# A change to a kernel

A Trainium2 kernel in Tile. Each change is traced through the code before it is run; then its result is given, and at the end why.

## The inputs

From the reference program:

~~~python
D_MODEL = 1024
BATCH = 1
SEQ = 256
DEPTH = 2
D_FF = 2816
EPS = 1e-6
Q_BLOCK = 128
NEG_INF = -1e30
MLA_HEADS = 8
MLA_NOPE_DIM = 64
MLA_ROPE_DIM = 32
MLA_V_DIM = 64
MLA_Q_RANK = 256
MLA_KV_RANK = 128
ROPE_BASE = 10000.0
DIFF_HEADS = 8
DIFF_HEAD_DIM = 32
POOL_WINDOWS = (2, 4, 8, 16)
POOL_GROUP = 128
POOL_WIDTH = POOL_GROUP * len(POOL_WINDOWS)
N_BRANCH = 3
BRANCH_WIDTH = 512
DIFF_QK = DIFF_HEADS * 2 * DIFF_HEAD_DIM
DIFF_V = DIFF_HEADS * 2 * DIFF_HEAD_DIM
GATE_WIDTH = N_BRANCH * D_MODEL
IN_SPLITS = (MLA_Q_RANK, MLA_KV_RANK, MLA_ROPE_DIM, DIFF_QK, DIFF_QK, DIFF_V, POOL_WIDTH, GATE_WIDTH)
IN_WIDTH = sum(IN_SPLITS)
HEAD_DIM = 64
D_PLE = 256
ATTN_Q_HEADS = 8
ATTN_KV_HEADS = 2
ATTN_GROUP = ATTN_Q_HEADS // ATTN_KV_HEADS
WINDOW = 128
ROPE_THETA = 500000.0
ROPE_DIM = HEAD_DIM // 4
MLSTM_HEADS = 4
MLSTM_CHUNK = 64
MLSTM_CONV = 4
GATE_CAP = 15.0
RWKV_HEADS = 4
RWKV_W_RANK = 64
RWKV_A_RANK = 64
RWKV_G_RANK = 128
RWKV_GN_EPS = 64e-5
def setup_inputs(seed=0):
    out = dict(first_inputs(seed))
    for name, value in second_inputs(seed + 1).items():
        if name != "x":
            out[name + "_2"] = value
    return out
def setup_inputs(seed=0):
    import zlib
    import numpy as np
    out = dict(_drawn_inputs(seed))
    spreads = {}
    factors = {'ffn1_norm': 2.886,
     'mla_q_norm': 8.0,
     'mla_kv_norm': 7.595,
     'diff_subln': 3.265,
     'pool_b': 3.71,
     'ffn2_norm': 3.968,
     'attn_sinks_2': 4.088,
     'mlstm_i_bias_2': 64.0,
     'rwkv_k_k_2': 34.408,
     'rwkv_ln_b_2': 8.0,
     'ln_ffn2_post_2': 3.016,
     'ln_ple_pre_2': 4.111}
    for name, (base, spread) in spreads.items():
        noise = np.random.default_rng([zlib.crc32(name.encode()), seed]).standard_normal(out[name].shape)
        drawn = base * np.exp(spread * noise) if base else spread * noise
        out[name] = __import__('jax').numpy.asarray(drawn.astype(out[name].dtype))
    for name, factor in factors.items():
        out[name] = (out[name] * factor).astype(out[name].dtype)
    return out
~~~

## The kernel

This version passes the check below. Parts that the changes do not touch are left out, as marked.

~~~python
import math
from contextlib import ExitStack, contextmanager
import numpy as np
import concourse.bass as bass
from concourse import mybir
F32 = mybir.dt.float32
F32R = mybir.dt.float32r
I32 = mybir.dt.int32
BF16 = mybir.dt.bfloat16
BF16_NP = mybir.dt.np(BF16)
AF = mybir.ActivationFunctionType
ALU = mybir.AluOpType
AX = mybir.AxisListType
PSUM = bass.MemoryType.PSUM
P = 128
T = 256
D = 1024
DFF = 2816
DEPTH = 2
CH = 2048
NG = DFF // 256
NEG = -1e30
MAGIC = 1.5 * 2.0 ** 23
EPS = 1e-6
def _cols(v):
    v = np.asarray(v).reshape(-1)
    return np.ascontiguousarray(v.reshape(-1, P).T)
def _chunks(w, c):
    K, N = w.shape
    a = w.reshape(K // P, P, N // c, c).transpose(2, 1, 0, 3)
    return np.ascontiguousarray(a).reshape(N // c, P, (K // P) * c)
def _kchunks(w, nk):
    K, N = w.shape
    a = w.reshape(K // (P * nk), nk, P, N).transpose(0, 2, 1, 3)
    return np.ascontiguousarray(a).reshape(K // (P * nk), P, nk * N)
def _vec_names():
    out = []
    for l in range(DEPTH):
        out += [(f"a_ffn1_{l}", 8), (f"a_mix_{l}", 8), (f"a_qn_{l}", 2), (f"a_kvn_{l}", 1), (f"a_sub_{l}", 1),
                (f"a_pb_{l}", 4), (f"a_ps_{l}", 4), (f"a_ffn2_{l}", 8), (f"a_lam_{l}", 4)]
    out += [("a_fin", 8)]
    for l in range(DEPTH):
        out += [(f"b_{n}_{l}", 8) for n in ("f1i", "f1o", "mxi", "mxo", "f2i", "f2o", "pli", "plo", "mu")]
        out += [(f"b_{n}_{l}", 2) for n in ("w0", "a0", "kk", "ka", "rk", "lnw", "lnb", "mn")]
        out += [(f"b_cv_{l}", 16), (f"b_ib_{l}", 1), (f"b_fb_{l}", 1)]
    return out
def _const_names():
    return [("ident", 128), ("ones", 128), ("rot", 128),
            ("rot2", 128), ("icnt", 64), ("m4", 4), ("m2", 2), ("invf1", 1),
            ("invf2", 1)]
def _mask_names():
    return [("cz", 256), ("sw", 256), ("lz", 256), ("bd", 128), ("mk4", 512), ("mx1", 128), ("ms", 640), ("rst", 256)]
def _offsets(names):
    o, off = {}, 0
    for n, w in names:
        o[n] = (off, w)
        off += w
    return o, off
def layout(inp):
    a = {k: np.asarray(v) for k, v in inp.items()}
    d = {}
    d["xT"] = np.ascontiguousarray(a["x"][0].T.reshape(8, P, T).transpose(1, 0, 2))
    d["pos1"] = a["positions"].reshape(1, T)
    for f in (1, 2):
# ... lines 65 to 68 left out
    d["a_win_q"] = np.stack([_chunks(w[l][:, :256], 256)[0] for l in range(DEPTH)])
    d["a_win_kv"] = np.stack([_chunks(w[l][:, 256:416], 160)[0] for l in range(DEPTH)])
    d["a_win"] = np.stack([_chunks(w[l][:, 416:], 256) for l in range(DEPTH)])
    uq = a["mla_w_uq"].reshape(DEPTH, 256, 8, 96)
    uq = np.concatenate([uq[..., :64].reshape(DEPTH, 256, 512), uq[..., 64:].reshape(DEPTH, 256, 256)], axis=2)
    d["a_wuq"] = np.stack([_kchunks(uq[l], 2)[0] for l in range(DEPTH)])
    ukv = a["mla_w_ukv"].reshape(DEPTH, 128, 8, 128)
    d["a_wukv"] = np.ascontiguousarray(
        np.concatenate([ukv[..., :64].reshape(DEPTH, 128, 512), ukv[..., 64:].reshape(DEPTH, 128, 512)], axis=2))
    d["a_wpool"] = np.ascontiguousarray(a["pool_w"].transpose(0, 2, 1, 3)).reshape(DEPTH, P, 512)
    wb = a["w_branch"].reshape(DEPTH, 3, 4, P, 2, 512).transpose(0, 4, 1, 3, 2, 5)
    d["a_wbr"] = np.ascontiguousarray(wb).reshape(DEPTH, 6, P, CH)
    d["a_wout"] = np.stack([_chunks(a["w_out"][l], 256) for l in range(DEPTH)])
    b = {k[:-2]: x for k, x in a.items() if k.endswith("_2")}
    d["pos2"] = b["positions"].reshape(1, T)
    d["pT"] = np.ascontiguousarray(b["p"][:, 0].transpose(0, 2, 1).reshape(DEPTH, 2, P, T).transpose(0, 2, 1, 3))
    for f in (1, 2):
        w = b[f"w_ffn{f}_in"]
        d[f"b_wgate{f}"] = np.stack([_chunks(w[l][:, :DFF], 256) for l in range(DEPTH)])
        d[f"b_wup{f}"] = np.stack([_chunks(w[l][:, DFF:], 256) for l in range(DEPTH)])
        d[f"b_wdown{f}"] = np.stack([_kchunks(b[f"w_ffn{f}_out"][l], 2) for l in range(DEPTH)])
    w = b["w_in"]
    pair = [h for i in range(4) for h in (i, i + 4)]
    wq = w[:, :, :512].reshape(DEPTH, D, 8, 64)[:, :, pair].reshape(DEPTH, D, 512)
    d["b_win_aq"] = np.stack([_chunks(wq[l], 256) for l in range(DEPTH)])
    d["b_win_akv"] = np.stack([_chunks(w[l][:, 512:768], 256)[0] for l in range(DEPTH)])
    d["b_win_m"] = np.stack([_chunks(w[l][:, 768:1792], 256) for l in range(DEPTH)])
    wif = np.zeros((DEPTH, D, 64), np.float32)
    wif[:, :, 0:4] = w[:, :, 1792:1796]
    wif[:, :, 32:36] = w[:, :, 1796:1800]
    d["b_win_if"] = np.stack([_chunks(wif[l], 64)[0] for l in range(DEPTH)])
    d["b_win_r"] = np.stack([_chunks(w[l][:, 1800:], 256) for l in range(DEPTH)])
    z64 = np.zeros((DEPTH, 64, 256), np.float32)
    d["b_wrk"] = np.ascontiguousarray(np.concatenate(
        [np.concatenate([b["rwkv_w_up"], z64], axis=1), np.concatenate([z64, b["rwkv_a_up"]], axis=1),
         b["rwkv_g_up"]], axis=2))
    wo = b["w_out"]
    wo = np.concatenate([wo[:, :512].reshape(DEPTH, 8, 64, D)[:, pair].reshape(DEPTH, 512, D), wo[:, 512:]], axis=1)
    d["b_wout"] = np.stack([_kchunks(wo[l], 2) for l in range(DEPTH)])
    d["b_wpg"] = np.stack([_chunks(b["w_ple_gate"][l], 256) for l in range(DEPTH)])
    d["b_wpp"] = np.stack([_kchunks(b["w_ple_proj"][l], 2)[0] for l in range(DEPTH)])
    d["b_sink"] = np.ascontiguousarray(b["attn_sinks"][:, pair]).reshape(DEPTH, 1, 8)
    v = {}
    for l in range(DEPTH):
        for n, k in (("f1i", "ln_ffn1_pre"), ("f1o", "ln_ffn1_post"), ("mxi", "ln_mix_pre"), ("mxo", "ln_mix_post"),
                     ("f2i", "ln_ffn2_pre"), ("f2o", "ln_ffn2_post"), ("pli", "ln_ple_pre"), ("plo", "ln_ple_post"),
                     ("mu", "rwkv_mu"), ("w0", "rwkv_w0"), ("a0", "rwkv_a0"), ("kk", "rwkv_k_k"), ("ka", "rwkv_k_a"),
                     ("rk", "rwkv_r_k"), ("lnw", "rwkv_ln_w"), ("lnb", "rwkv_ln_b"), ("mn", "mlstm_norm")):
            v[f"b_{n}_{l}"] = _cols(b[k][l])
        v[f"b_cv_{l}"] = np.concatenate([_cols(b["mlstm_conv"][l][j]) for j in range(4)], axis=1)
        z124 = np.zeros((124, 1), np.float32)
        v[f"b_ib_{l}"] = np.concatenate([b["mlstm_i_bias"][l].reshape(4, 1), z124])
        v[f"b_fb_{l}"] = np.concatenate([b["mlstm_f_bias"][l].reshape(4, 1), z124])
        v[f"a_ffn1_{l}"] = _cols(a["ffn1_norm"][l])
        v[f"a_mix_{l}"] = _cols(a["mix_norm"][l])
        v[f"a_qn_{l}"] = _cols(a["mla_q_norm"][l])
        v[f"a_kvn_{l}"] = _cols(a["mla_kv_norm"][l])
        v[f"a_sub_{l}"] = np.concatenate([a["diff_subln"][l]] * 2).reshape(P, 1)
        v[f"a_pb_{l}"] = _cols(a["pool_b"][l])
        v[f"a_ps_{l}"] = _cols(a["pool_scale"][l])
        v[f"a_ffn2_{l}"] = _cols(a["ffn2_norm"][l])
        lam = np.stack([a["diff_lambda_q1"][l], a["diff_lambda_q2"][l],
                        a["diff_lambda_k1"][l], a["diff_lambda_k2"][l]], axis=1)
        v[f"a_lam_{l}"] = np.concatenate([lam, np.zeros((96, 4), np.float32)], axis=0)
    v["a_fin"] = _cols(a["final_norm"])
    d["vec"] = np.ascontiguousarray(np.concatenate([v[n] for n, _ in _vec_names()], axis=1))
    c = {}
    c["ident"] = np.eye(P)
    c["ones"] = np.ones((P, P))
    p = np.arange(P)
    rot = np.zeros((P, P))
    for m in range(P):
        if m % 32 < 16:
            rot[m + 16, m] = -1.0
        else:
            rot[m - 16, m] = 1.0
    c["rot"] = rot
    m = {}
    up = (p[None, :] > p[:, None]).astype(np.float32)
    zero = np.zeros((P, P))
    m["cz"] = np.concatenate([zero, up], axis=1)
    m["sw"] = np.concatenate([1 - up, up], axis=1)
    m["lz"] = np.concatenate([up.T, zero], axis=1)
    bd = (p[None, :] // 64 == p[:, None] // 64).astype(np.float32)
    m["bd"] = bd
    inc = up + np.eye(P)
    m["mk4"] = np.concatenate([up * bd, inc * bd, up * bd, inc * bd], axis=1)
    m["mx1"] = ((p[:, None] + 1 == p[None, :]) & (p[:, None] % 2 == 0)).astype(np.float32)
    ms = []
    for z in (2, 4, 8, 16, 32):
        r, q = p[:, None] // z, p[None, :] // z
        ms.append(((r == q + 1) & (q % 2 == 0)).astype(np.float32))
    m["ms"] = np.concatenate(ms, axis=1)
    m["rst"] = np.broadcast_to(np.arange(T) % 64 != 0, (P, T)).astype(np.float32)
    rot = np.zeros((P, P))
    for q in range(P):
        if q % 64 < 8:
            rot[q + 8, q] = -1.0
        elif q % 64 < 16:
            rot[q - 8, q] = 1.0
    c["rot2"] = rot
    t = np.arange(16)
    c["icnt"] = np.broadcast_to(np.concatenate([1.0 / np.minimum(t + 1, wd) for wd in (2, 4, 8, 16)]), (P, 64))
    c["m4"] = (p[:, None] // 32 == np.arange(4)[None]).astype(np.float32)
    c["m2"] = (p[:, None] // 64 == np.arange(2)[None]).astype(np.float32)
    c["invf1"] = (np.float32(10000.0) ** (-(p % 16).astype(np.float32) / np.float32(16)))[:, None]
    fr = np.float32(500000.0) ** (-(2 * (p % 8)).astype(np.float32) / np.float32(16))
    c["invf2"] = np.where(p % 64 < 16, fr, 0)[:, None]
    d["cst"] = np.ascontiguousarray(
        np.concatenate([np.asarray(c[n], np.float32) for n, _ in _const_names()], axis=1))
    d["msk"] = np.ascontiguousarray(
        np.concatenate([np.asarray(m[n]) for n, _ in _mask_names()], axis=1).astype(BF16_NP))
    return d
def two(b):
    return b.rearrange("p (a t) -> p a t", a=2)
def four(b):
    return b.rearrange("p (a t) -> p a t", a=4)
def bc(x, n):
    return x.unsqueeze(1).to_broadcast([x.shape[0], n, x.shape[1]])
class Net:
    def __init__(s, tc, ctx, A):
        s.tc, s.nc, s.A, s.n, s.tags, s.last = tc, tc.nc, A, 0, {}, {}
        nc = s.nc
        ctx.enter_context(s.phase(
            "net",
            dict(x=1, vec=1, cst=1, msk=1, mhalf=1, cs=2, raw=4, wh=8, wl=8, act=8, sq=3, rb=3,
                 csum=2, row=6, v2=4, r2=4),
            dict(mm=2, st=1)))
        s.voff, nv = _offsets(_vec_names())
        s.coff, ncst = _offsets(_const_names())
        s.moff, nm = _offsets(_mask_names())
        s.x = s.tile([P, 8, T], "x")
        s.vec = s.tile([P, nv], "vec")
        s.cst = s.tile([P, ncst], "cst")
        s.msk = s.tile([P, nm], "msk", BF16)
        nc.sync.dma_start(out=s.vec, in_=A["vec"])
        nc.scalar.dma_start(out=s.x[:, 0:2], in_=A["xT"][:, 0:2])
        nc.scalar.dma_start(out=s.x[:, 2:8], in_=A["xT"][:, 2:8])
        nc.scalar.dma_start(out=s.cst, in_=A["cst"])
        nc.scalar.dma_start(out=s.msk, in_=A["msk"])
        s.mhalf = s.tile([P, 16], "mhalf")
        nc.vector.memset(s.mhalf, -0.5)
        nc.scalar.activation(s.tile([P, 2], "v2"), s.mhalf[:, :2], AF.Silu)
    @contextmanager
    def phase(s, name, sb, ps):
        s.n += 1
        with s.tc.tile_pool(name=f"{name}_{s.n}", bufs=1, reuse_waits="tile") as a, \
                s.tc.tile_pool(name=f"{name}p_{s.n}", bufs=1, space=PSUM, reuse_waits="tile") as b:
            old = s.tags
            s.tags = {**old, **{t: (a, n) for t, n in sb.items()}, **{t: (b, n) for t, n in ps.items()}}
            yield
            s.tags = old
    def tile(s, shape, tag, dt=F32):
        s.n += 1
        pool, bufs = s.tags[tag]
        return pool.tile(shape, dt, tag=tag, name=f"{tag}_{s.n}", bufs=bufs)
    def t2(s, tag, dt=F32):
        return s.tile([P, 2, T], tag, dt)
    def ps(s, tag):
        return s.tile([P, 512], tag)
    def v(s, name, k=0, n=1):
        o, w = s.voff[name]
        return s.vec[:, o + k:o + k + n]
    def c(s, name, lo=0, hi=None):
        o, w = s.coff[name]
        return s.cst[:, o + lo:o + (w if hi is None else hi)]
    def m(s, name, lo=0, hi=None):
        o, w = s.moff[name]
        return s.msk[:, o + lo:o + (w if hi is None else hi)]
    def fetch(s, out, ap):
        s.tc.keep_in_program_order(s.nc.sync.dma_start(out=out, in_=ap))
    def weights(s, aps, n=CH, parts=4, tags=("wh", "wl")):
        ns = n if isinstance(n, tuple) else (n,) * len(aps)
        np_ = -(-ns[0] // 1024)
        raws = []
        for i in range(np_):
            for ap, n in zip(aps, ns):
                m = n // np_
                raws.append(s.tile([P, 1024], "raw"))
                s.fetch(raws[-1][:, :m], ap[:, i * m:(i + 1) * m])
        out = [Weight(n // parts) for n in ns]
        for i in range(parts):
            for j, w in enumerate(out):
                p, o = divmod(i * np_, parts)
                raw, o = raws[p * len(aps) + j], o // np_ * w.m
                hi, lo = (s.tile([P, 512], t, F32R) for t in tags)
                s.split(hi[:, :w.m], lo[:, :w.m], raw[:, o:o + w.m])
                w.parts.append((hi, lo))
        return out
    def chain(s, ins):
        i = ins.ins
        prev = s.last.get(i.engine)
        if prev is not None:
            s.tc.add_manual_dep(i, prev.name, mybir.DependencyInfo(mybir.DependencyClass.NoSync, mybir.DependencyReason.DATA),
                                reason="chain")
        s.last[i.engine] = i
        return ins
    def mm3(s, out, w, c, n, a, start, stop, pin=lambda i: i):
        w = w.cols(c, n)
        for i, (x, y) in enumerate(((0, 0), (0, 1), (1, 0))):
            pin(s.nc.tensor.matmul(out, lhsT=w[x], rhs=a[y], start=start and i == 0,
                                   stop=stop and i == 2, skip_group_check=True))
    def mm3t(s, out, w, c, n, a, h, start, stop):
        w = w.cols(c, n)
        for i, (x, y) in enumerate(((0, 0), (1, 0), (0, 1))):
            s.nc.tensor.matmul(out, lhsT=a[y][:, h * P:h * P + P], rhs=w[x], start=start and i == 0,
                               stop=stop and i == 2, skip_group_check=True)
    def gemm(s, aps, act, tags=("mm", "mm", "mm"), width=256, ws=None, mid=None):
        ws = ws or s.weights(aps, 8 * width)
        bs = [s.ps(t) for _, t in zip(ws, tags)]
        def tile(k, w, b):
            width = w.m // 2
            for j in range(-(-width // P)):
                m = min(P, width - j * P)
                s.mm3(b[:m, j * T:(j + 1) * T], w, k * width + j * P, m, act[k], k == 0 and j == 0, k == 7)
        for k in range(6):
            for w, b in zip(ws, bs):
                tile(k, w, b)
        if mid:
            mid()
        for w, b in zip(ws, bs):
            tile(6, w, b)
            tile(7, w, b)
        return bs
    def gemm_t(s, ap, act, tag="mm"):
        w, = s.weights([ap])
        b = s.ps(tag)
        for k in range(8):
            for h in range(2):
                s.mm3t(b[:, h * T:(h + 1) * T], w, k * T, T, act[k], h, k == 0 and h == 0, k == 7)
        return b
    def rstd(s, ss, n, dim, eps=EPS, tv="v2", tr="r2"):
        v, r = s.tile([P, n], tv), s.tile([P, n], tr)
        s.nc.vector.tensor_scalar(v, ss, 1.0 / dim, eps, op0=ALU.mult, op1=ALU.add)
        s.nc.gpsimd.tensor_tensor(r, v, s.mhalf[:, :n], op=ALU.pow)
        return r, v
    def colsum(s, sq):
        b = s.ps("st")
        for h in range(2):
            s.nc.tensor.matmul(b[:, h:h + 1], lhsT=sq[:, h * P:(h + 1) * P], rhs=s.c("ones", 0, 1),
                               start=True, stop=True)
        return b[:, 0:2]
    def spread_ps(s, r, pin=lambda i: i):
        b = s.ps("st")
        for h in range(2):
            pin(s.nc.tensor.matmul(b[:, h * P:(h + 1) * P], lhsT=r[:, h:h + 1].to_broadcast([P, P]), rhs=s.c("ident"),
                                   start=True, stop=True))
        return b[:, :T]
    def spread(s, r, scale=1.0, tag="rb"):
        o = s.tile([P, T], tag)
        s.nc.scalar.activation(o, s.spread_ps(r), AF.Copy, scale=scale)
        return o
    def split(s, hi, lo, src, gain=None, pin=lambda i: i):
        nc = s.nc
        if gain is None:
            pin(nc.scalar.activation(hi, src, AF.Copy))
            pin(nc.vector.tensor_tensor(lo, src, hi.bitcast(F32), op=ALU.subtract))
        else:
            pin(nc.scalar.activation(hi, src, AF.Copy if isinstance(gain, float) else AF.Identity, scale=gain))
            pin(nc.vector.scalar_tensor_tensor(lo, src, gain, hi.bitcast(F32), op0=ALU.mult, op1=ALU.subtract))
class Weight:
    def __init__(w, m):
        w.m, w.parts = m, []
    def cols(w, c, n):
        i, o = divmod(c, w.m)
        assert o + n <= w.m
        return [t[:, o:o + n] for t in w.parts[i]]
class Wide:
    def __init__(w, s, n, tag, dt=F32):
        w.s, w.n, w.tag, w.dt, w.ts = s, n, tag, dt, {}
    def quad(w, i):
        if i not in w.ts:
            w.ts[i] = w.s.tile([P, min(4, w.n - 4 * i), T], w.tag, w.dt)
        return w.ts[i]
    def __getitem__(w, k):
        return w.quad(k // 4)[:, k % 4]
    def pair(w, b):
        return w.quad(b // 2)[:, (b % 2) * 2:(b % 2) * 2 + 2]
class Act:
    def __init__(a, s, n, tag="act"):
        a.hi, a.lo = Wide(s, n, tag, F32R), Wide(s, n, tag, F32R)
    def __getitem__(a, k):
        return a.hi[k], a.lo[k]
class Norm:
    def __init__(n, s, gain):
        n.s, n.gain = s, gain
        n.act = Act(s, 8)
        n.acc = None
    def tile(n, k, pin=lambda i: i):
        if n.gain:
            n.s.split(*n.act[k], n.s.x[:, k], n.s.v(n.gain, k), pin)
    def squares(n, b):
        s = n.s
        nc = s.nc
        sq = s.t2("sq")
        nc.scalar.activation(sq, s.x[:, 2 * b:2 * b + 2], AF.Square)
        if n.acc is not None:
            nc.vector.tensor_tensor(sq, n.acc, sq, op=ALU.add)
        n.acc = sq
    def step(n, b):
        n.tile(2 * b)
        n.tile(2 * b + 1)
        n.squares(b)
    def finish(n):
        s = n.s
        t = s.tile([P, T], "csum")
        s.nc.vector.tensor_tensor(t, n.acc[:, 0], n.acc[:, 1], op=ALU.add)
        n.r, n.var = s.rstd(s.colsum(t), 2, D)
class Final(Norm):
    def __init__(n, s, fin, gain):
        super().__init__(s, gain)
        n.fin, n.acc2 = fin, None
        n.both = s.tile([P, 8], "both")
        s.nc.vector.tensor_tensor(n.both, s.v(fin, 0, 8), s.v(gain, 0, 8), op=ALU.mult)
    def tile(n, k, pin=lambda i: i):
        n.s.split(*n.act[k], n.s.x[:, k], n.both[:, k:k + 1], pin)
    def squares(n, b):
        super().squares(b)
        s = n.s
        sq = s.t2("sq2")
        for i in range(2):
            s.nc.scalar.activation(sq[:, i], s.x[:, 2 * b + i], AF.Square, scale=s.v(n.fin, 2 * b + i))
        if n.acc2 is not None:
            s.nc.vector.tensor_tensor(sq, n.acc2, sq, op=ALU.add)
        n.acc2 = sq
    def finish(n):
        super().finish()
        s = n.s
        nc = s.nc
        n.r1, n.r = n.r, s.tile([P, 2], "r2")
        t, w = s.tile([P, T], "csum"), s.tile([P, 2], "v2")
        nc.vector.tensor_tensor(t, n.acc2[:, 0], n.acc2[:, 1], op=ALU.add)
        nc.vector.tensor_tensor(w, n.r1, n.r1, op=ALU.mult)
        nc.vector.tensor_tensor(w, w, s.colsum(t), op=ALU.mult)
        r2, _ = s.rstd(w, 2, D)
        nc.vector.tensor_tensor(n.r, n.r1, r2, op=ALU.mult)
    def apply(n):
        s = n.s
        rb = s.spread(n.r1)
        for k in range(8):
            s.nc.vector.scalar_tensor_tensor(s.x[:, k], s.x[:, k], s.v(n.fin, k), rb, op0=ALU.mult, op1=ALU.mult)
class Post:
    ORDER = (6, 0, 1, 2, 3, 4, 5, 7)
    def __init__(p, s, gain):
        p.s, p.gain, p.yg, p.sq, p.sum, p.n = s, gain, [None] * 4, {}, None, 0
    def total(p, sq, stop=False):
        s = p.s
        if p.sum is None:
            p.sum = s.ps("st")
        for h in range(2):
            s.chain(s.nc.tensor.matmul(p.sum[:, h:h + 1], lhsT=sq[:, h * P:(h + 1) * P], rhs=s.c("ones", 0, 1),
                                       start=p.n == 0 and h == 0, stop=stop, skip_group_check=True))
        p.n += 1
    def scale(p, o, bank):
        s = p.s
        if p.yg[o // 2] is None:
            p.yg[o // 2] = s.t2("yg")
        s.chain(s.nc.scalar.activation(p.yg[o // 2][:, o % 2], bank[:, o % 2], AF.Copy, scale=s.v(p.gain, o)))
    def step(p, o, bank, late=False):
        s = p.s
        nc = s.nc
        if o in (6, 7):
            p.sq[o] = s.tile([P, T], "csum")
# ... lines 432 to 450 left out
    def finish(p, eps, half, nxt, out=None):
# ... lines 452 to 458 left out
        v, r = s.tile([P, 2], "v2"), s.tile([P, 2], "r2")
        s.chain(nc.vector.tensor_scalar(v, p.sum[:, 0:2], 1.0 / (D * half * half), eps / (half * half), op0=ALU.mult, op1=ALU.add))
        nc.gpsimd.tensor_tensor(r, v, s.mhalf[:, :2], op=ALU.pow)
        rb = s.spread_ps(r, s.chain)
        def mul(k, n):
            y = p.yg[k // 2][:, k % 2:k % 2 + n]
            s.chain(nc.vector.tensor_tensor(y, y, bc(rb, n), op=ALU.mult))
        def add(k, n):
            s.chain(nc.vector.tensor_tensor(s.x[:, k:k + n], s.x[:, k:k + n], p.yg[k // 2][:, k % 2:k % 2 + n], op=ALU.add))
# ... lines 468 to 471 left out
        for b in range(4):
            if b < 3:
                mul(2 * b + 2, 2)
            if nxt is not None:
                nxt.tile(2 * b, s.chain)
                nxt.tile(2 * b + 1, s.chain)
# ... lines 478 to 481 left out
            if out is not None:
                s.fetch(out[:, 2 * b:2 * b + 2], s.x[:, 2 * b:2 * b + 2])
        if nxt is not None:
            nxt.finish()
def ffn(s, nrm, wg, wu, wd, evac, ws=None, ahead=None, pre=None, mid=None):
# ... lines 487 to 504 left out
    for j in range(NG):
# ... lines 506 to 517 left out
        nc.vector.tensor_tensor(ga, two(g), bc(rb, 2), op=ALU.mult)
        nc.scalar.activation(ga, ga, AF.Silu)
        if j:
            u, = s.gemm([wu[j]], act, ("acc" if j == 1 else "up",))
# ... lines 522 to 531 left out
FFN_SB = dict(ga=3, hh=3, hl=3, dh=4, dl=4)
FFN_PS = dict(acc=4, up=1)
def ffn_a(s, nrm, l, f, nxt, ws=None, ahead=None, pre=None):
    nc, A = s.nc, s.A
    with s.phase("fa", dict(t=2, **FFN_SB), FFN_PS):
        rh = []
        def evac(o, bank):
            if o % 2 == 0:
                return
            if not rh:
                rh.append(s.spread(nrm.r, 0.5))
            t = s.t2("t")
            nc.vector.tensor_tensor(t, bank, bc(rh[0], 2), op=ALU.mult)
            xs = s.x[:, o - 1:o + 1]
            nc.vector.tensor_tensor(xs, xs, t, op=ALU.add)
            nxt.step(o // 2)
# ... lines 548 to 550 left out
def rope_table(s, pos_ap, invf):
    nc = s.nc
    pi_ = s.tile([P, T], "row", I32)
    nc.scalar.dma_start(out=pi_, in_=pos_ap.to_broadcast([P, T]))
    ang, k, r = s.tile([P, T], "row"), s.tile([P, T], "row"), s.tile([P, T], "row")
# ... lines 556 to 568 left out
    sin, cos = s.tile([P, T], "cs"), s.tile([P, T], "cs")
# ... lines 570 to 574 left out
def distances(s, pos_ap):
    nc = s.nc
    pk, pq = s.tile([P, T], "row", I32), s.tile([P, 2], "posq", I32)
    nc.scalar.dma_start(out=pk, in_=pos_ap.to_broadcast([P, T]))
    nc.scalar.dma_start(out=pq, in_=pos_ap.rearrange("o (h p) -> (o p) h", p=P))
    hk, lk = s.tile([P, T], "row"), s.tile([P, T], "row")
    hq, lq = s.tile([P, 2], "v2"), s.tile([P, 2], "r2")
    for src, hi, lo in ((pk, hk, lk), (pq, hq, lq)):
        sh = s.tile([P, T], "row", I32)[:, :src.shape[1]]
# ... lines 584 to 587 left out
    dm = s.tile([P, 384], "dist")
    for h, o in ((1, slice(0, 256)), (0, slice(256, 384))):
        ks = slice(0, 256) if h else slice(0, 128)
        t = s.tile([P, T], "row")[:, ks]
# ... lines 592 to 596 left out
SMX = dict(mx=3, sm=3, rs=3)
def softmax_rows(s, sc):
    nc = s.nc
    mx, sm, rs = s.tile([P, 2], "mx"), s.tile([P, 2], "sm"), s.tile([P, 2], "rs")
    nc.vector.tensor_reduce(mx, sc, axis=AX.X, op=ALU.max, negate=True)
    for i in range(2):
        nc.scalar.activation(sc[:, i], sc[:, i], AF.Exp, bias=mx[:, i:i + 1], accum_out=sm[:, i:i + 1])
    nc.vector.reciprocal(rs, sm)
    return rs
def transposed(s, blocks):
    nc = s.nc
    b = s.ps("PT")
    for i, a in enumerate(blocks):
        nc.tensor.transpose(b[:, i * P:(i + 1) * P], a, s.c("ident"))
    t = s.tile([P, len(blocks) * P], "pT")
    nc.scalar.activation(t, b[:, :len(blocks) * P], AF.Copy)
    return t
def ahead_ffn(s, b, f, l):
    return lambda: s.weights([s.A[f"{b}_wgate{f}"][l, 0], s.A[f"{b}_wup{f}"][l, 0], s.A[f"{b}_wgate{f}"][l, 1]])
def ahead_a(s, l):
    A = s.A
    return lambda: s.weights([A["a_win_q"][l], A["a_win_kv"][l], A["a_win"][l, 6]], (CH, 1280, CH))
def mix_a(s, nrm, l, nxt, ws, ahead):
    with s.phase("ma", dict(th=6, y=4, qk=4, cc=4, sc=3, pT=2, qm=2, lam=3, o8=2, **SMX),
                 dict(S=2, PT=2, O=1)):
        return _mix_a(s, nrm, l, nxt, ws, ahead)
def _mix_a(s, nrm, l, nxt, ws, ahead):
    nc, A = s.nc, s.A
# ... lines 625 to 631 left out
    ckv, kr = s.tile([P, T], "row"), s.tile([32, T], "row")
# ... lines 633 to 637 left out
    cka = (s.tile([P, T], "row", F32R), s.tile([P, T], "row", F32R))
# ... lines 639 to 641 left out
    sq1 = s.tile([P, T], "row")
    nc.vector.tensor_tensor(sq1, sq[:, 0], sq[:, 1], op=ALU.add)
    rq, _ = s.rstd(s.colsum(sq1), 2, 256)
    sq2 = s.tile([P, T], "row")
    nc.scalar.activation(sq2, ckv, AF.Square)
    rk, _ = s.rstd(s.colsum(sq2), 2, P)
    rqb, rkb = s.spread(rq, 96 ** -0.5), s.spread(rk)
    pin = s.tile([P, 4, T], "th")
# ... lines 650 to 679 left out
    ks = s.tile([32, T], "row")
# ... lines 681 to 695 left out
    vm, vd = s.tile([P, 2, 512], "cc"), None
    for h in range(2):
        b = s.ps("S")
        s.mm3t(b, wkv, 512, 512, cka, h, True, True)
        nc.scalar.activation(vm[:, h], b, AF.Copy, scale=rk[:, h:h + 1])
    ym, yd, yp = Act(s, 4, "y"), Act(s, 4, "qk"), Act(s, 4, "y")
    wp, = s.weights([A["a_wpool"][l]], 512, 1)
    aa = [s.tile([P, 4, T], "th"), s.tile([P, 4, T], "th")]
    pq = Act(s, 4, "th")
    cur = pin
    for st in range(4):
        sh = 1 << st
        dst = aa[st % 2]
        nc.vector.tensor_tensor(dst[:, st:, sh:], cur[:, st:, sh:], cur[:, st:, :T - sh], op=ALU.add)
        nc.vector.tensor_copy(dst[:, st:, :sh], cur[:, st:, :sh])
        m = s.tile([P, T], "row")
        nc.vector.scalar_tensor_tensor(m[:, 16:], dst[:, st, 16:], 0.5 / sh, pin[:, st, 16:], op0=ALU.mult, op1=ALU.subtract)
        nc.vector.tensor_tensor(m[:, :16], dst[:, st, :16], s.c("icnt", 16 * st, 16 * st + 16), op=ALU.mult)
        nc.vector.tensor_tensor(m[:, :16], m[:, :16], pin[:, st, :16], op=ALU.subtract)
        s.split(*pq[st], m)
        cur = dst
    for c in range(2):
        b = s.ps("S")
        for j in range(2):
            g = 2 * c + j
            s.mm3(b[:, j * T:(j + 1) * T], wp, g * P, P, pq[g], j == 0, True)
        for j in range(2):
            g = 2 * c + j
            y = s.tile([P, T], "row")
            nc.vector.tensor_scalar(y, b[:, j * T:(j + 1) * T], s.v(f"a_pb_{l}", g), s.v(f"a_ps_{l}", g),
                                    op0=ALU.add, op1=ALU.mult)
            s.split(*yp[g], y)
    dqk = Wide(s, 8, "cc")
    vd = []
    def proj(j):
        if j < 4:
            b, = s.gemm([A["a_win"][l, j]], act)
            nc.vector.scalar_tensor_tensor(dqk.pair(j), two(b), 32 ** -0.5 if j < 2 else 1.0, r2, op0=ALU.mult, op1=ALU.mult)
        else:
            if not vd:
                vd.append(s.tile([P, 2, 512], "cc"))
            b = s.gemm_t(A["a_win"][l, j], act)
            for h in range(2):
                nc.scalar.activation(vd[0][:, h, (j - 4) * T:(j - 3) * T], b[:, h * T:(h + 1) * T], AF.Copy,
                                     scale=nrm.r[:, h:h + 1])
    th = Wide(s, 24, "th")
    def gate(i):
        b, = s.gemm([A["a_win"][l, 8 + i]], act)
        g = th.pair(i)
        nc.vector.tensor_tensor(g, two(b), r2, op=ALU.mult)
        nc.scalar.activation(g, g, AF.Tanh, scale=0.5)
    def mla(qt):
        nk = P * (qt + 1)
        ob = s.ps("O")
        for pr in range(4):
            b = s.ps("S")
            for e in range(2):
                nc.tensor.matmul(b[:, e * nk:(e + 1) * nk], lhsT=qT[2 * pr + e][:96, qt * P:(qt + 1) * P],
                                 rhs=kT[2 * pr + e][:96, :nk], start=True, stop=True)
            sc = s.tile([P, 2, nk], "sc")
            nc.vector.scalar_tensor_tensor(sc, bc(s.m("cz", 0 if qt else P, 256), 2), NEG, two(b[:, :2 * nk]),
                                           op0=ALU.mult, op1=ALU.add)
            rs = softmax_rows(s, sc)
            for e in range(2):
                nc.vector.tensor_scalar(sc[:, e], sc[:, e], rs[:, e:e + 1], None, op0=ALU.mult)
            pt = transposed(s, [sc[:, e, j * P:(j + 1) * P] for e in range(2) for j in range(qt + 1)])
            for e in range(2):
                hd = 2 * pr + e
                for j in range(qt + 1):
                    i = e * (qt + 1) + j
                    nc.tensor.matmul(ob[e * 64:e * 64 + 64, pr * P:(pr + 1) * P], lhsT=vm[:, j, hd * 64:hd * 64 + 64],
                                     rhs=pt[:, i * P:(i + 1) * P], start=j == 0, stop=j == qt, skip_group_check=True)
            if pr == 3:
                ts = slice(qt * P, (qt + 1) * P)
                s.split(ym.hi.quad(0)[:, :, ts], ym.lo.quad(0)[:, :, ts], four(ob))
            yield
    lv = s.v(f"a_lam_{l}", 0, 4)
    lp, le, nlam = (s.tile([P, 2], "lam") for _ in range(3))
    nc.vector.tensor_tensor(lp[:32], lv[:32, 0:2], lv[:32, 2:4], op=ALU.mult)
    lb = s.ps("st")
    nc.tensor.matmul(lb[:, :2], lhsT=s.c("ones")[:32], rhs=lp[:32], start=True, stop=True)
    nc.scalar.activation(le, lb[:, :2], AF.Exp)
    nc.vector.tensor_tensor(nlam[:, 0:1], le[:, 1:2], le[:, 0:1], op=ALU.subtract)
    nc.vector.tensor_scalar(nlam[:, 0:1], nlam[:, 0:1], lam0, None, op0=ALU.subtract)
    nc.vector.tensor_scalar(nlam[:, 1:2], s.v(f"a_sub_{l}"), 1.0 - lam0, None, op0=ALU.mult)
    def diff(qt):
        nk = P * (qt + 1)
        ob = s.ps("O")
        dm = s.dist[:, 0:256] if qt else s.dist[:, 256:384]
        for j in range(4):
            qm = s.tile([P, 4, P], "qm")
            for i in range(4):
                nc.vector.tensor_scalar(qm[:, i], dqk[j][:, qt * P:(qt + 1) * P], s.c("m4", i, i + 1), None, op0=ALU.mult)
            for e in range(2):
                hd = 2 * j + e
                b = s.ps("S")
                for m in range(2):
                    nc.tensor.matmul(b[:, m * nk:(m + 1) * nk], lhsT=qm[:, 2 * e + m], rhs=dqk[4 + j][:, :nk],
                                     start=True, stop=True)
                sc = s.tile([P, 2, nk], "sc")
                nc.vector.scalar_tensor_tensor(sc, bc(dm, 2), -(2.0 ** -(hd + 1)), two(b[:, :2 * nk]), op0=ALU.mult, op1=ALU.add)
                rs = softmax_rows(s, sc)
                nc.vector.tensor_tensor(rs[:, 1:2], rs[:, 1:2], nlam[:, 0:1], op=ALU.mult)
                nc.vector.tensor_scalar(sc[:, 1], sc[:, 1], rs[:, 1:2], None, op0=ALU.mult)
                nc.vector.scalar_tensor_tensor(sc[:, 0], sc[:, 0], rs[:, 0:1], sc[:, 1], op0=ALU.mult, op1=ALU.add)
                pt = transposed(s, [sc[:, 0, i * P:(i + 1) * P] for i in range(qt + 1)])
                for i in range(qt + 1):
                    nc.tensor.matmul(ob[:, hd * 64:hd * 64 + 64], lhsT=pt[:, i * P:(i + 1) * P],
                                     rhs=vd[0][:, i, hd * 64:hd * 64 + 64], start=i == 0, stop=i == qt, skip_group_check=True)
                if hd == 7:
                    o3 = ob.rearrange("p (a d) -> p a d", a=8)
                    o = s.tile([P, 8, 64], "qm")
                    nc.scalar.activation(o, o3, AF.Square)
                    ss = s.tile([P, 8], "o8")
                    nc.vector.tensor_reduce(ss, o, axis=AX.X, op=ALU.add)
                    r, _ = s.rstd(ss, 8, 64, tv="o8", tr="o8")
                    nc.vector.tensor_tensor(o, o3, r.unsqueeze(2).to_broadcast([P, 8, 64]), op=ALU.mult)
                    tb = s.ps("PT")
                    of = o.rearrange("p a d -> p (a d)")
                    for i in range(4):
                        nc.tensor.transpose(tb[:, i * P:(i + 1) * P], of[:, i * P:(i + 1) * P], s.c("ident"))
                    ts = slice(qt * P, (qt + 1) * P)
                    s.split(yd.hi.quad(0)[:, :, ts], yd.lo.quad(0)[:, :, ts], four(tb), nlam[:, 1:2])
                yield
    def items():
        yield from mla(1)
        yield from mla(0)
        yield from diff(1)
        yield from diff(0)
    it = items()
    for j in range(6):
        proj(j)
        next(it)
    for i in range(12):
        gate(i)
        for _ in range(2 if i % 2 == 0 else 1):
            next(it, None)
    for _ in it:
        pass
    ma = Act(s, 8)
    mg = Wide(s, 8, "qk")
    for n, y in ((2, yp), (0, ym), (1, yd)):
        for hf in range(2):
            w, = s.weights([A["a_wbr"][l, hf * 3 + n]])
            bs = [s.ps("S" if hf else "mm"), s.ps("S" if hf else "mm")]
            for k in range(4):
                for o in range(4):
                    s.mm3(bs[o // 2][:, (o % 2) * T:(o % 2 + 1) * T], w, k * 512 + o * P, P,
                          y[k], k == 0 and o % 2 == 0, k == 3)
            for i in range(2):
                g, m = th.pair(4 * n + 2 * hf + i), mg.pair(2 * hf + i)
                if n == 2:
                    nc.vector.scalar_tensor_tensor(m, g, 1.0, two(bs[i]), op0=ALU.add, op1=ALU.mult)
                else:
                    t = s.t2("sc")
                    nc.vector.scalar_tensor_tensor(t, g, 1.0, two(bs[i]), op0=ALU.add, op1=ALU.mult)
                    nc.vector.tensor_tensor(m, m, t, op=ALU.add)
                if n == 1:
                    s.split(ma.hi.pair(2 * hf + i), ma.lo.pair(2 * hf + i), m, 0.5)
    def add(b, ps):
        xs = s.x[:, 2 * b:2 * b + 2]
        nc.vector.tensor_tensor(xs, xs, two(ps), op=ALU.add)
        nxt.step(b)
    b0, b1 = s.gemm([A["a_wout"][l, 0], A["a_wout"][l, 1]], ma)
    add(0, b0)
    add(1, b1)
    ws = [s.weights([A["a_wout"][l, j]]) for j in (2, 3)]
    ready = ahead()
    for j in (2, 3):
        b, = s.gemm(None, ma, ("S",), ws=ws[j - 2])
        add(j, b)
    nxt.finish()
    return ready
def rwkv(s, nrm, l, rb, first, yh, yl):
    nc, A = s.nc, s.A
    act, r2 = nrm.act, bc(rb, 2)
    U = Wide(s, 8, "ra")
    def shift(j, b):
        u, d = s.t2("ud"), s.t2("ud")
        nc.vector.tensor_tensor(u, two(b), r2, op=ALU.mult)
        nc.vector.tensor_tensor(d[:, :, 1:], u[:, :, :T - 1], u[:, :, 1:], op=ALU.subtract)
        nc.vector.tensor_scalar(d[:, :, 0:1], u[:, :, 0:1], -1.0, None, op0=ALU.mult)
        for i in range(2):
            nc.vector.scalar_tensor_tensor(U[2 * j + i], d[:, i], s.v(f"b_mu_{l}", 2 * j + i), u[:, i], op0=ALU.mult, op1=ALU.add)
    half, omk, gam = s.tile([P, 4], "half"), s.tile([P, 2], "omk"), s.tile([P, 2, 4], "gam")
    nc.vector.tensor_scalar(half[:, 0:2], s.v(f"b_w0_{l}", 0, 2), 0.5, None, op0=ALU.mult)
    nc.vector.tensor_scalar(half[:, 2:4], s.v(f"b_a0_{l}", 0, 2), 0.5, None, op0=ALU.mult)
    nc.vector.tensor_scalar(omk, s.v(f"b_ka_{l}", 0, 2), -1.0, 1.0, op0=ALU.mult, op1=ALU.add)
    b3, b1, b0 = first
    shift(3, b3)
    wrk = s.tile([P, 768], "ra")
    s.fetch(wrk, A["b_wrk"][l])
    tw, sg = s.tile([P, T], "row"), s.tile([P, T], "sg")
    nc.scalar.activation(tw[:64], U[6][:64], AF.Tanh)
    nc.scalar.activation(tw[64:], U[6][64:], AF.Copy)
    nc.scalar.activation(sg, U[7], AF.Tanh, scale=0.5)
    nc.vector.tensor_scalar(sg, sg, 1.0, None, op0=ALU.add)
    yield
    bw, ba = s.ps("rw"), s.ps("rw")
    for b, o in ((bw, 0), (ba, 256)):
        for j in range(2):
            nc.tensor.matmul(b[:, j * T:(j + 1) * T], lhsT=wrk[:, o + j * P:o + (j + 1) * P], rhs=tw, start=True, stop=True)
    lw, a = s.t2("el"), s.t2("el")
    for j in range(2):
        nc.scalar.activation(lw[:, j], bw[:, j * T:(j + 1) * T], AF.Tanh, bias=half[:, j:j + 1], scale=0.5)
        nc.scalar.activation(a[:, j], ba[:, j * T:(j + 1) * T], AF.Tanh, bias=half[:, 2 + j:3 + j], scale=0.5)
    cdec = -0.5 * math.exp(-0.5)
    nc.vector.tensor_scalar(lw, lw, 1.0, cdec, op0=ALU.add, op1=ALU.mult)
    nc.vector.tensor_scalar(a, a, 1.0, 0.5, op0=ALU.add, op1=ALU.mult)
    LE = s.tile([P, 2, 2, T], "ra")
    L, E = LE[:, 0], LE[:, 1]
    for j in range(2):
        nc.vector.tensor_tensor_scan(L[:, j], s.m("rst"), lw[:, j], 0.0, op0=ALU.mult, op1=ALU.add)
    nc.scalar.activation(E, L, AF.Exp)
    Ei, Ep = s.t2("el"), s.t2("el")
    nc.scalar.activation(Ei, L, AF.Exp, scale=-1.0)
    ep4, l4, e4 = (x.rearrange("p a (c t) -> p a c t", c=4) for x in (Ep, L, E))
    nc.vector.memset(ep4[:, :, :, 0:1], 1.0)
    for j in range(2):
        nc.scalar.activation(ep4[:, j, :, 1:], l4[:, j, :, :63], AF.Exp)
    nc.vector.tensor_copy(gam.unsqueeze(3), e4[:, :, :, 63:64])
    yield
    shift(1, b1)
    b2, = s.gemm([A["b_win_r"][l, 2]], act)
    k3 = U.pair(1)
    sq, kk = s.t2("el"), s.t2("el")
    for j in range(2):
        kc = s.v(f"b_kk_{l}", j)
        nc.scalar.activation(sq[:, j], U[2 + j], AF.Square, scale=kc)
        nc.vector.tensor_scalar(kk[:, j], U[2 + j], kc, None, op0=ALU.mult)
    bs = s.ps("st")
    for h in range(2):
        for j in range(2):
            nc.tensor.matmul(bs[:, (2 * h + j) * 2:(2 * h + j) * 2 + 2], lhsT=sq[:, j, h * P:(h + 1) * P], rhs=s.c("m2"),
                             start=True, stop=True)
    v8, rn = s.tile([P, 8], "t8"), s.tile([P, 8], "t8")
    nc.vector.tensor_scalar(v8, bs[:, :8], 1e-24, None, op0=ALU.max)
    nc.gpsimd.tensor_tensor(rn, v8, s.mhalf[:, :8], op=ALU.pow)
    yield
    bn = s.ps("rw")
    rx = s.tile([P, 8, 64], "ud")
    nc.vector.tensor_copy(rx, rn.unsqueeze(2).to_broadcast([P, 8, 64]))
    rxf = rx.rearrange("p a d -> p (a d)")
    for j in range(2):
        for h in range(2):
            q = (2 * h + j) * 2
            nc.tensor.matmul(bn[:, j * T + h * P:j * T + (h + 1) * P],
                             lhsT=rxf[:, q * 64:(q + 2) * 64], rhs=s.c("ident"), start=True, stop=True)
    k2 = s.t2("el")
    for j in range(2):
        nc.vector.tensor_scalar(k2[:, j], a[:, j], s.v(f"b_ka_{l}", j), omk[:, j:j + 1], op0=ALU.mult, op1=ALU.add)
    nc.vector.tensor_tensor(k2, k2, k3, op=ALU.mult)
    nc.vector.tensor_tensor(kk, kk, two(bn), op=ALU.mult)
    AR, BK = s.tile([P, 4, 2, P], "rp"), s.tile([P, 2, 2, T], "ra")
    v4 = lambda x: x.rearrange("p a (h t) -> p (a h) t", h=2)
    nc.vector.scalar_tensor_tensor(AR[:, :, 0], v4(kk), -1.0, v4(Ep), op0=ALU.mult, op1=ALU.mult)
    nc.vector.tensor_tensor(kk, kk, a, op=ALU.mult)
    nc.vector.tensor_tensor(BK[:, 0], kk, Ei, op=ALU.mult)
    nc.vector.tensor_tensor(BK[:, 1], k2, Ei, op=ALU.mult)
    BKm = [s.tile([P, 2, 2, T], "ra") for _ in range(2)]
    nc.vector.tensor_scalar(BKm[0], BK, s.c("m2", 0, 1), None, op0=ALU.mult)
    nc.scalar.activation(BKm[1], BK, AF.Copy, scale=s.c("m2", 1, 2))
    shift(0, b0)
    nc.vector.tensor_tensor(AR[:, :, 1], v4(U.pair(0)), v4(E), op=ALU.mult)
    shift(2, b2)
    yield
    bon = s.tile([P, 2, 2, T], "rp")
    for j in range(2):
        nc.vector.scalar_tensor_tensor(bon[:, 0, j], U[j], s.v(f"b_rk_{l}", j), k2[:, j], op0=ALU.mult, op1=ALU.mult)
    bb = s.ps("rw")
    bdf = s.tile([P, P], "bdf")
# ... lines 967 to 974 left out
    def tok(dst, f):
        b = s.ps("rw")
        for h in range(2):
            for j in range(2):
                nc.tensor.transpose(b[:, (2 * h + j) * P:(2 * h + j + 1) * P], f(j, h), s.c("ident"))
        nc.scalar.activation(dst, two(b), AF.Copy)
    tA, tV = s.tile([P, 2, 2, T], "rp"), s.tile([P, 2, 2, T], "rp")
# ... lines 982 to 984 left out
    for h in range(2):
        for j in range(2):
            for e in range(2):
# ... lines 988 to 992 left out
                if u % 2 == 0:
                    un.append(s.tile([P, 2, 512], "ra"))
# ... lines 995 to 1000 left out
    X, T_, Z = (s.tile([P, 8, P], "ra") for _ in range(3))
# ... lines 1002 to 1037 left out
    MV = s.t2("el")
# ... lines 1039 to 1043 left out
    TA = s.tile([P, 4, P], "el")
# ... lines 1045 to 1058 left out
    S = None
    for c in range(4):
# ... lines 1061 to 1070 left out
        if c < 3:
# ... lines 1072 to 1078 left out
            S1 = s.tile([P, 2, P], "S_")
# ... lines 1080 to 1084 left out
            S = S1
# ... lines 1086 to 1093 left out
    mu, ss = s.tile([P, 8], "t8"), s.tile([P, 8], "t8")
    nc.vector.tensor_reduce(mu, y8, axis=AX.X, op=ALU.add)
    nc.vector.tensor_scalar(mu, mu, 1.0 / 64, None, op0=ALU.mult)
    yc, sq = s.tile([P, 8, 64], "el"), s.tile([P, 8, 64], "el")
# ... lines 1098 to 1100 left out
    rg, _ = s.rstd(ss, 8, 64, 64e-5, "t8", "t8")
# ... lines 1102 to 1115 left out
def mlstm(s, nrm, l, rb, yh, yl):
    nc, A = s.nc, s.A
    act, r2 = nrm.act, bc(rb, 2)
    b, = s.gemm([A["b_win_if"][l]], act, width=64)
    gi, gf, one = (s.tile([4, T], "row") for _ in range(3))
    bi = s.tile([P, 2], "t8")
# ... lines 1122 to 1130 left out
    G, M = s.tile([4, T], "row"), s.tile([4, T], "row")
# ... lines 1132 to 1141 left out
    cm = s.tile([P, 16], "cm")
    nc.scalar.activation(cm[:, 0:8], bt[:, 0:8], AF.Copy)
    nc.scalar.activation(cm[:, 8:16], bt[:, 8:16], AF.Exp)
    qk = s.tile([P, 4, T], "att")
# ... lines 1146 to 1160 left out
    qm = s.tile([P, 2, 2, T], "att")
    for e in range(2):
        nc.vector.tensor_scalar(qm[:, e], qk[:, 0:2], s.c("m2", e, e + 1), None, op0=ALU.mult)
    va = s.tile([P, 2, 4, 65], "va")
# ... lines 1165 to 1175 left out
    nu = s.tile([P, 2, 4, 65], "nu")
    nb = None
    for hd in range(4):
# ... lines 1179 to 1181 left out
        wm = s.tile([P, 384], "sc")
# ... lines 1183 to 1201 left out
    de, ss, t8 = s.tile([P, 8], "t8"), s.tile([P, 8], "t8"), s.tile([P, 8], "t8")
    q8 = s.tile([P, 8, 64], "sc")
# ... lines 1204 to 1211 left out
    rr, _ = s.rstd(ss, 8, 64, EPS, "t8", "t8")
    nc.vector.tensor_tensor(rr, rr, de, op=ALU.mult)
    h8 = s.tile([P, 8, 64], "sc")
# ... lines 1215 to 1222 left out
    hg = s.tile([P, 2], "t8")
# ... lines 1224 to 1227 left out
def swa(s, nrm, l, rb, yh, yl):
    nc, A = s.nc, s.A
    act, r2 = nrm.act, bc(rb, 2)
    cos, sin = s.cs2
    sk = s.tile([P, 8], "sink")
    s.fetch(sk, A["b_sink"][l].to_broadcast([P, 8]))
    def rope(x, n):
        b = s.ps("PT")
        nc.tensor.matmul(b[:, :n * T], lhsT=s.c("rot2"), rhs=x.rearrange("p a t -> p (a t)"), start=True, stop=True)
        t = s.tile([P, n, T], "sc")
        nc.vector.tensor_tensor(t, b[:, :n * T].rearrange("p (a t) -> p a t", a=n), bc(sin, n), op=ALU.mult)
        nc.vector.tensor_tensor(x, x, bc(cos, n), op=ALU.mult)
        nc.vector.tensor_tensor(x, x, t, op=ALU.add)
# ... lines 1241 to 1246 left out
    vt = s.tile([P, 2, P], "vt")
# ... lines 1248 to 1253 left out
    q = s.tile([P, 4, T], "att")
# ... lines 1255 to 1259 left out
    for qt in (1, 0):
        nk = P * (qt + 1)
        ob = s.ps("O")
        for i in range(4):
# ... lines 1264 to 1267 left out
            sc = s.tile([P, 2, nk], "sc")
            nc.vector.scalar_tensor_tensor(sc, bc(s.m("sw", 0 if qt else P, 256), 2), NEG, two(b[:, :2 * nk]),
                                           op0=ALU.mult, op1=ALU.add)
            mx, sm, es, rs = (s.tile([P, 2], "t8") for _ in range(4))
# ... lines 1272 to 1293 left out
def ahead_b(s, l):
    return lambda: s.weights([s.A["b_win_r"][l, j] for j in (3, 1, 0)])
def mix_b(s, nrm, l, nxt, ws, ahead):
    nc, A = s.nc, s.A
# ... lines 1298 to 1306 left out
            def items():
                yield from ml
                yield from sw
# ... lines 1310 to 1333 left out
def ffn_b(s, nrm, l, f, nxt, ws, ahead, mid=None, fill=None):
    A = s.A
    post = Post(s, f"b_f{f}o_{l}")
    ready = ffn(s, nrm, A[f"b_wgate{f}"][l], A[f"b_wup{f}"][l], A[f"b_wdown{f}"][l], post.step, ws, ahead, mid=mid)
    if fill:
        fill()
    post.finish(EPS, 0.5, nxt)
    return ready
def block_b(s, n, ws, out, done):
    nc, A = s.nc, s.A
    for l in range(DEPTH):
# ... lines 1345 to 1356 left out
        with s.phase("pl", dict(pj=2), {}):
            pj = Wide(s, 8, "pj")
            def proj():
                for b in range(4):
                    ps = s.ps("mm")
                    for k in range(2):
                        for j in range(2):
                            o = (2 * b + j) * P
                            s.mm3(ps[:, j * T:(j + 1) * T], pw[0], k * D + o, P, (pa[0][:, k], pa[1][:, k]), k == 0 and j == 0, k == 1)
                    nc.scalar.activation(pj.pair(b), two(ps), AF.Copy)
            def early():
                pt = s.t2("ga")
                s.fetch(pt, A["pT"][l])
                pa.extend((s.t2("pt", F32R), s.t2("pt", F32R)))
                s.split(pa[0], pa[1], pt)
                pw.extend(s.weights([A["b_wpp"][l]], tags=("ph", "pl")))
            def ahead():
                return s.weights([A["b_wpg"][l, j] for j in range(3)])
# ... lines 1375 to 1381 left out
                def gate(k, n, ps):
                    g = s.t2("pg")[:, :n]
                    nc.vector.tensor_tensor(g, ps, bc(rb, n), op=ALU.mult)
                    nc.scalar.activation(g, g, AF.Tanh, scale=0.5)
                    o = pj.pair(k // 2)
                    oi = o[:, k % 2:k % 2 + n]
                    nc.vector.scalar_tensor_tensor(oi, g, 1.0, oi, op0=ALU.add, op1=ALU.mult)
                    for i in range(n):
                        post.step(k + i, o, True)
# ... lines 1391 to 1409 left out
def program(tc, A, out, stop=None):
    with ExitStack() as ctx:
        s = Net(tc, ctx, A)
        nc = s.nc
        def done(tag):
            if stop == tag:
                nc.sync.dma_start(out=out, in_=s.x)
                return True
        if stop == "T":
# ... lines 1419 to 1423 left out
            mix_b(s, n, 0, Norm(s, "b_f2i_0"), ahead_b(s, 0)(), ahead_ffn(s, "b", 2, 0))
            nc.sync.dma_start(out=out, in_=s.x)
            return
        n = Norm(s, "a_ffn1_0")
        for k in range(8):
            n.tile(k)
        def pre():
            for b in range(4):
                n.squares(b)
            n.finish()
# ... lines 1434 to 1453 left out
def kernel(**inputs):
# ... lines 1455 to 1459 left out
    A = {n: nc.dram_tensor(n, v.shape, mybir.dt.from_np(v.dtype), kind="ExternalInput").ap() for n, v in arrays.items()}
    out = nc.dram_tensor("out", (P, 8, T), F32, kind="ExternalOutput").ap()
# ... lines 1462 to 1467 left out
~~~

## The check

Each version is built for the chip and then run in the instruction-level simulator with its race detector on. The run must end, and the outputs must be finite and agree with the reference within bounds. A version can fail by a data race, a semaphore race, a deadlock, NaN or inf, wrong values, a read of memory that it has not written, or a refusal by the build. The simulator fills memory that was never written with NaN and refuses most reads of bytes that still belong to an earlier tile. Tile gives a tile its slot at its first write; tiles of one tag take their slots in the order in which the code first writes them, while other ready work may be reordered; a deadlock over slots is found when the kernel is built.

## Change 1, to the kernel above

~~~diff
--- before.py
+++ after.py
@@ -201,14 +201,12 @@
         s.vec = s.tile([P, nv], "vec")
         s.cst = s.tile([P, ncst], "cst")
         s.msk = s.tile([P, nm], "msk", BF16)
-        nc.sync.dma_start(out=s.vec, in_=A["vec"])
-        nc.scalar.dma_start(out=s.x[:, 0:2], in_=A["xT"][:, 0:2])
-        nc.scalar.dma_start(out=s.x[:, 2:8], in_=A["xT"][:, 2:8])
-        nc.scalar.dma_start(out=s.cst, in_=A["cst"])
-        nc.scalar.dma_start(out=s.msk, in_=A["msk"])
         s.mhalf = s.tile([P, 16], "mhalf")
         nc.vector.memset(s.mhalf, -0.5)
         nc.scalar.activation(s.tile([P, 2], "v2"), s.mhalf[:, :2], AF.Silu)
+        s.fetch(s.x[:, 0:2], A["xT"][:, 0:2])
+        s.fetch(s.vec, A["vec"])
+        s.rest = [(s.x[:, 2:8], A["xT"][:, 2:8]), (s.cst, A["cst"]), (s.msk, A["msk"])]
     @contextmanager
     def phase(s, name, sb, ps):
         s.n += 1
@@ -246,6 +244,8 @@
                 m = n // np_
                 raws.append(s.tile([P, 1024], "raw"))
                 s.fetch(raws[-1][:, :m], ap[:, i * m:(i + 1) * m])
+                if s.rest:
+                    s.fetch(*s.rest.pop(0))
         out = [Weight(n // parts) for n in ns]
         for i in range(parts):
             for j, w in enumerate(out):
~~~

### Trace

1. The diff, hunk by hunk.
   - `Net.__init__`: five start-up DMAs are removed: `vec` on sync, and `x[:, 0:2]`, `x[:, 2:8]`, `cst` and `msk` on scalar.
   - After the `mhalf` memset and the Silu, two `s.fetch` calls load `x[:, 0:2]` and `vec`. The other three (destination, source) pairs go into the list `s.rest`.
   - `weights`: after each raw fetch, one pair is popped from `s.rest` and fetched. Tags `x`, `vec`, `cst`, `msk` and `raw` are touched. No PSUM bank or shape changes.

2. `s.fetch` is `s.tc.keep_in_program_order(s.nc.sync.dma_start(out=out, in_=ap))`, and it uses only `s.tc` and `s.nc`, set on the first line of `__init__`. Each pair is `(out, ap)`, matching `fetch(s, out, ap)`, so `s.fetch(*s.rest.pop(0))` has two arguments. `s.rest` is set before any call of `weights`, so no attribute is missing. These are plain copies without cast or transpose; the Trainium skill gives simple loads to sync, so the operands are legal.

3. The Silu reads `s.mhalf[:, :2]` and not `cst` or `vec`. The memset above it writes those bytes. Moving the DMAs after it takes nothing from it.

4. Drain of the list in a first `weights` call with two aps of n = 2048: `np_ = 2`, so the loop runs 2 x 2 = 4 raw fetches.
   - Trip 1 fetches raw 0, then `x[:, 2:8]`.
   - Trip 2 fetches raw 1, then `cst`.
   - Trip 3 fetches raw 2, then `msk`.
   - Trip 4 fetches raw 3 with `s.rest` empty.
   
   With a single ap the first call would fetch two pairs and the next call the third. Raw has 4 slots and the popped DMAs write tag `x`, `cst` or `msk`, so they take no raw slot. A slot cycle does not arise from them: these are bufs=1 tiles first written once in the kernel-long pool.

5. Question: does any code read the postponed bytes before the first `weights` call is traced? The main path in `program` is `n = Norm(s, "a_ffn1_0")` followed by `for k in range(8): n.tile(k)`.
   - `Norm.__init__` makes `Act(s, 8)` and sets fields. `Wide` creates tiles lazily. It calls no `weights`.
   - `n.tile(k)` runs `n.s.split(*n.act[k], n.s.x[:, k], n.s.v(n.gain, k), pin)`, with a gain that is a non-empty name.
   - `split` then issues `nc.scalar.activation(hi, src, ..., scale=gain)` and a `scalar_tensor_tensor` that also reads `src`.

6. By hand:
   - k = 0 reads `x[:, 0]` and a column of `vec`, both written by the fetches in `__init__`.
   - k = 1 reads `x[:, 1]`, also covered by `x[:, 0:2]`.
   - k = 2 reads `x[:, 2]`. Its only load is the first entry of `s.rest`, still in a Python list. No DMA instruction for it exists in the trace at this point.
   - k = 5 and k = 7 are the same, since 2 to 7 all lie in `x[:, 2:8]`.

7. Could an earlier `weights` call have emptied the entry? Between `Net(tc, ctx, A)` and `n = Norm(...)` the printed code defines `done` and has the `stop == "T"` branch, which calls `mix_b` and returns. Lines 1419 to 1423 are left out; what is printed around them belongs to the stop branch. The default run has `stop=None`. No printed call on the main path fetches weights before the eight tiles.

8. Could Tile reorder the load ahead of the reads? Tile derives RAW, WAR and WAW from access history in the order traced. For k = 2 the read comes first and the later DMA into `x[:, 2:8]` is a write after a read, so the DMA is made to wait for the split. The order is therefore fixed the wrong way round, and no data race follows: the accesses are ordered.

9. Is the slot itself legal? `x` got its slot at the fetch into `x[:, 0:2]`, so the build can place the tile. The bytes of columns 2 to 7 belong to `x` but were never written. The net pool is the first one, so they hold the simulator's NaN fill. `hi` and `lo` of tiles 2 to 7 would be NaN and feed the first gemm.

10. Remaining readers: `pre` runs `n.squares(b)` over all of `x` and `colsum` with `s.c("ones", 0, 1)`. `pre` is only defined at that point; its call lies in lines left out (`ffn`), so its order against `weights` is not judged. Whether `rope_table` or `distances` reads `cst` early is also left out. Neither can mend step 6.

11. Forecast: the first fault met is the split of `x[:, 2]`, a read of memory never written, certain on every schedule because step 8 pins the load behind it. NaN in the gemm and outputs is its consequence and ranks second. The wiring of the fetches themselves is sound.

Verdict before the run: it reads memory that it has not written, or goes out of bounds (chance of passing: 4 in 100).

### Result

The version read memory that it had not written, or went out of bounds.

~~~text
RuntimeError: Attempt to read data for sbuf tensor x_2_61 (id: 6) accessed memory that's uninitialized
~~~

## Trying a fix

Step 6 found it. The message's `x_2_61` is `s.x`: `phase` makes `s.n` 1 and the first tile, tag `x`, makes it 2. Its columns 2 to 7 are loaded only from `s.rest`, after the eight `n.tile(k)` calls, so their fetch must be traced in `__init__`.

~~~diff
--- before.py
+++ after.py
@@ -207,5 +207,6 @@
         s.fetch(s.x[:, 0:2], A["xT"][:, 0:2])
         s.fetch(s.vec, A["vec"])
-        s.rest = [(s.x[:, 2:8], A["xT"][:, 2:8]), (s.cst, A["cst"]), (s.msk, A["msk"])]
+        s.fetch(s.x[:, 2:8], A["xT"][:, 2:8])
+        s.rest = [(s.cst, A["cst"]), (s.msk, A["msk"])]
     @contextmanager
     def phase(s, name, sb, ps):
~~~

All eight columns of `x` and `vec` now have their loads traced before the splits read them. `s.rest` keeps `cst` and `msk`, and even a first `weights` call with one ap makes two raw fetches and drains both. No slot is added. The remaining risk is a left-out line, such as the place of `pre` or `rope_table`, that reads `cst` before any `weights` call; that likely comes later. Chance of passing: 82 in 100.

The patched version passed the check.

The run confirms that the early fetch of `x[:, 2:8]` closes the fault and that `cst` and `msk`, still postponed, arrive before their readers; the patched version was not run on a chip. It is a cure, giving up only the delay of the `x` load. The forecast's "a first `weights` call with one ap makes two raw fetches" holds for 2048 columns; `np_ = -(-ns[0] // 1024)` gives one for 512. For the place of the `cst` readers the try rested on left-out lines. It also said that the fetch must be traced in `__init__`; it only has to be traced before the first split that reads those columns, and `__init__` is one such place.

## Why change 1 failed

Tile derives dependencies from accesses in the order in which they are traced, so it cannot supply a write that the code issues only after the read; it orders that write behind the read. Before the change, the scalar DMA into `s.x[:, 2:8]` stood in `__init__`, ahead of every reader. On a chip the splits would take whatever SBUF held for six of the eight columns.

The trace in hindsight. Step 6 decided it, with step 8 fixing the order. The result settles the doubt in step 7: the left-out lines did not empty the list before the reads. Step 10 left the call of `pre` and the readers `rope_table` and `distances` open; the pass of the patched version, which still postpones `cst` and `msk`, shows that no reader there came too early. The NaN that step 9 expects in the first gemm was not seen, as the simulator stopped at the read. The four raw fetches and three pops of step 4 recount correctly for two aps of 2048 columns.

To carry over. When a load is moved from set-up into a list drained by a later call, find the first traced reader of each part of the tile, and check that the draining call is traced before it.
